# A change to a kernel

A Trainium2 kernel in Tile. Each change is traced through the code before it is run; then its result is given, and at the end why.

## The inputs

From the reference program:

~~~python
D_MODEL = 1024
BATCH = 1
SEQ = 512
DEPTH = 2
GRID_W = 64
NA_HEADS = 8
NA_HEAD_DIM = 64
NA_WIN_ROWS = 8
NA_WIN_COLS = 16
NA_WIDTH = NA_HEADS * NA_HEAD_DIM
MLA_HEADS = 8
MLA_Q_RANK = 384
MLA_KV_RANK = 256
MLA_NOPE_DIM = 64
MLA_ROPE_DIM = 32
MLA_V_DIM = 64
MLA_WIDTH = MLA_HEADS * MLA_V_DIM
ROPE_BASE = 10000.0
Q_BLOCK = 128
N_EXPERTS = 16
EC_CAPACITY = 2
EXPERT_FF = 1024
PLE_DIM = 256
RMS_EPS = 1e-6
IN_SPLITS = [NA_WIDTH, NA_WIDTH, NA_WIDTH, MLA_Q_RANK, MLA_KV_RANK, MLA_ROPE_DIM, D_MODEL, D_MODEL]
IN_COLS = sum(IN_SPLITS)
IN_CUTS = [int(c) for c in np.cumsum(IN_SPLITS)[:-1]]
kernel_name = "hybrid_na_mla_ec_moe_encoder"
_drawn_inputs = setup_inputs
def setup_inputs(seed: int = 0) -> dict:
    key = jax.random.key(seed)
    ks = jax.random.split(key, 24)
    def nrm(k, shape, scale):
        return jax.random.normal(k, shape, jnp.float32) * scale
    def gain(k, shape):
        return 1.0 + 0.01 * jax.random.normal(k, shape, jnp.float32)
    L, D = DEPTH, D_MODEL
    return {
        "x": nrm(ks[0], (BATCH, SEQ, D), 1.0),
        "p": nrm(ks[1], (DEPTH, BATCH, SEQ, PLE_DIM), 1.0),
        "norm_mix": gain(ks[2], (L, D)),
        "w_in": nrm(ks[3], (L, D, IN_COLS), D ** -0.5),
        "na_rpb": nrm(ks[4], (L, NA_HEADS, 2 * NA_WIN_ROWS - 1, 2 * NA_WIN_COLS - 1), 0.02),
        "mla_q_norm": gain(ks[5], (L, MLA_Q_RANK)),
        "mla_wq_up": nrm(ks[6], (L, MLA_Q_RANK, MLA_HEADS * (MLA_NOPE_DIM + MLA_ROPE_DIM)), MLA_Q_RANK ** -0.5),
        "mla_kv_norm": gain(ks[7], (L, MLA_KV_RANK)),
        "mla_wkv_up": nrm(ks[8], (L, MLA_KV_RANK, MLA_HEADS * (MLA_NOPE_DIM + MLA_V_DIM)), MLA_KV_RANK ** -0.5),
        "w_na_o": nrm(ks[9], (L, NA_WIDTH, D), NA_WIDTH ** -0.5),
        "w_mla_o": nrm(ks[10], (L, MLA_WIDTH, D), MLA_WIDTH ** -0.5),
        "w_out": nrm(ks[11], (L, D, D), D ** -0.5),
        "norm_moe": gain(ks[12], (L, D)),
        "w_router": nrm(ks[13], (L, D, N_EXPERTS), D ** -0.5),
        "moe_w1": nrm(ks[14], (L, N_EXPERTS, D, EXPERT_FF), D ** -0.5),
        "moe_w3": nrm(ks[15], (L, N_EXPERTS, D, EXPERT_FF), D ** -0.5),
        "moe_w2": nrm(ks[16], (L, N_EXPERTS, EXPERT_FF, D), EXPERT_FF ** -0.5),
        "norm_ple": gain(ks[17], (L, D)),
        "ple_gate_w": nrm(ks[18], (L, D, D), D ** -0.5),
        "ple_w": nrm(ks[19], (L, PLE_DIM, D), PLE_DIM ** -0.5),
        "norm_final": gain(ks[20], (D,)),
    }
def setup_inputs(seed=0):
    import zlib
    import numpy as np
    out = dict(_drawn_inputs(seed))
    spreads = {}
    factors = {'norm_mix': 8.0,
     'na_rpb': 8.0,
     'mla_q_norm': 8.0,
     'mla_kv_norm': 8.0,
     'norm_moe': 4.176,
     'norm_ple': 185.445,
     'norm_final': 200.0}
    for name, (base, spread) in spreads.items():
        noise = np.random.default_rng([zlib.crc32(name.encode()), seed]).standard_normal(out[name].shape)
        drawn = base * np.exp(spread * noise) if base else spread * noise
        out[name] = __import__('jax').numpy.asarray(drawn.astype(out[name].dtype))
    for name, factor in factors.items():
        out[name] = (out[name] * factor).astype(out[name].dtype)
    return out
~~~

## The kernel

This version passes the check below. Parts that the changes do not touch are left out, as marked.

~~~python
from contextlib import ExitStack
import ml_dtypes
import numpy as np
import concourse.bass as bass
import concourse.tile as tile
from concourse import mybir
from concourse._compat import with_exitstack
F32 = mybir.dt.float32
F32R = mybir.dt.float32r
I32 = mybir.dt.int32
BF16 = mybir.dt.bfloat16
AF = mybir.ActivationFunctionType
ALU = mybir.AluOpType
AX = mybir.AxisListType
PSUM = bass.MemoryType.PSUM
P = 128
D = 1024
S = 512
NE = 16
CAP = 64
NEARLY = 5
ONE = 4
NA_ = 6
RING = 15
EARLY_END = ONE * 12 - 4
GATHER_B = 8
BLOCKED = 4
PLE_AT = 13
SPL = 3
GATED = (3, 6)
GW, GH = 64, 8
EPS = 1e-6
WIN = ((0, 192), (64, 256), (192, 256), (320, 192))
MARGIN = (0, 64, 64, 64)
NCH = (2, 3, 3, 2)
FIRST = (0, 0, 1, 2)
BOFF = (0, 192, 192, 448)
SLOT = {(0, 0): 0, (0, 1): 1, (1, 0): 2, (1, 1): 3, (1, 2): 4, (2, 1): 5, (2, 2): 6, (2, 3): 7, (3, 2): 8, (3, 3): 9}
@with_exitstack
def trunk(ctx, tc, a, out, L=2, dbg=None):
    nc = tc.nc
    ve, sc, gp, pe = nc.vector, nc.scalar, nc.gpsimd, nc.tensor
    dma = nc.sync.dma_start
    const = ctx.enter_context(tc.tile_pool(name="const", bufs=1))
    small = ctx.enter_context(tc.tile_pool(name="small", bufs=6))
    s8 = ctx.enter_context(tc.tile_pool(name="s8", bufs=15))
    psA = ctx.enter_context(tc.tile_pool(name="psA", bufs=3, space=PSUM))
    psS = ctx.enter_context(tc.tile_pool(name="psS", bufs=2, space=PSUM))
    psT = ctx.enter_context(tc.tile_pool(name="psT", bufs=2, space=PSUM))
    psO = ctx.enter_context(tc.tile_pool(name="psO", bufs=1, space=PSUM))
    def slot(dt=F32, shape=(P, 4, S)):
        return s8.tile(list(shape), dt, tag="s8", name="s8")
    x = const.tile([P, 4, D], F32, name="x")
    def load_x(c):
        dma(x[:, c, :], a["x"][c * P:(c + 1) * P, :])
    load_x(0)
    def load(name):
        t = const.tile(list(a[name].shape), F32, name=name)
        dma(t, a[name])
        return t
    ident = load("ident")
    def acopy(o, i, scale=1.0):
        sc.activation(o, i, AF.Copy, scale=scale)
    def bc(ap, n):
        return ap.unsqueeze(2).to_broadcast([P, ap.shape[1], n])
    def rstd_of(ss, n, width):
        v = small.tile([P, n], F32, tag="rs_v", name="rs_v")
        ve.tensor_scalar(v, ss, 1.0 / width, EPS, ALU.mult, ALU.add)
        y = small.tile([P, n], F32, tag="rs_y", name="rs_y")
        t = small.tile([P, n], F32, tag="rs_t", name="rs_t")
        yi = y.bitcast(I32)
        ve.tensor_scalar(yi, v.bitcast(I32), 1, None, ALU.arith_shift_right)
        ve.tensor_scalar(yi, yi, -1, 0x5F3759DF, ALU.mult, ALU.add)
        h = small.tile([P, n], F32, tag="rs_h", name="rs_h")
        ve.tensor_scalar(h, v, -0.5, None, ALU.mult)
        for _ in range(3):
            if n == 1:
                ve.scalar_tensor_tensor(t, y, y, h, ALU.mult, ALU.mult)
            else:
                ve.tensor_tensor(t, y, y, ALU.mult)
                ve.tensor_tensor(t, t, h, ALU.mult)
            ve.scalar_tensor_tensor(y, t, 1.5, y, ALU.add, ALU.mult)
        return y
    def split(ps, h, lo):
        acopy(h, ps)
        ve.tensor_sub(lo, ps, h.bitcast(F32))
    def mm3(ps, pairs):
        n = 3 * len(pairs)
        i = 0
        for (sh, sl), (mh, ml) in pairs:
            for s_, m_ in ((sh, mh), (sh, ml), (sl, mh)):
                pe.matmul(ps, s_, m_, start=(i == 0), stop=(i == n - 1))
                i += 1
    first = True
    for l in range(L):
        w_in = a["w_in"][l]
        wst = ExitStack()
        wp = wst.enter_context(tc.tile_pool(name=f"w{l}", bufs=3, reuse_waits="tile"))
        def load_w(src, kc, n):
            raw = wp.tile([P, kc, n], F32, tag="raw", bufs=2, name="raw")
            d = dma(raw, src.rearrange("(k p) n -> p k n", p=P))
            wh = wp.tile([P, kc, n], F32R, tag="wh", name="wh")
            wl = wp.tile([P, kc, n], F32R, tag="wl", name="wl")
            acopy(wh, raw)
            ve.tensor_sub(wl, raw, wh.bitcast(F32))
            return wh, wl, d
        hh = [slot(F32R) for _ in range(2)]
        hl = [slot(F32R) for _ in range(2)]
        hT_h = [hh[k // 4][:, k % 4, :] for k in range(8)]
        hT_l = [hl[k // 4][:, k % 4, :] for k in range(8)]
        with tc.tile_pool(name=f"n{l}", bufs=2, side="right", reuse_waits="tile") as np_:
            grow = np_.tile([P, D], F32, bufs=1, name="grow")
            dma(grow, a["g_mix"][l])
            for c in range(4):
                if first and c:
                    load_x(c)
                ss = small.tile([P, 1], F32, tag="ss", name="ss")
                xn = np_.tile([P, D], F32, tag="xn", name="xn")
# ... lines 119 to 122 left out
                for q in range(2):
                    ps = psT.tile([P, 4, P], F32, tag="T", name="tp")
# ... lines 125 to 130 left out
        def w_cols(c0, n):
            return [load_w(w_in[i * 512:(i + 1) * 512, c0:c0 + n], 4, n) for i in range(2)]
        def tok_proj(c0, n, sink):
            w = w_cols(c0, n)
            for cc in range(2):
                ps = psA.tile([P, 2, 256], F32, tag="A", name="tokp")
                for j in range(2):
                    c = 2 * cc + j
                    mm3(ps[:, j, :n], [((hT_h[k][:, c * P:(c + 1) * P], hT_l[k][:, c * P:(c + 1) * P]),
                                        (w[k // 4][0][:, k % 4, :], w[k // 4][1][:, k % 4, :])) for k in range(8)])
                sink(2 * cc, ps)
        def t_proj(c0, sink):
            w = w_cols(c0, 256)
            for j in range(2):
                ps = psA.tile([P, S], F32, tag="A", name="tp_")
                mm3(ps, [((w[k // 4][0][:, k % 4, j * P:(j + 1) * P], w[k // 4][1][:, k % 4, j * P:(j + 1) * P]),
                          (hT_h[k], hT_l[k])) for k in range(8)])
                sink(j, ps)
        lt = ExitStack()
        lp = lt.enter_context(tc.tile_pool(name=f"lat{l}", bufs=1, side="right", reuse_waits="tile"))
        lat = lp.tile([P, 4, 704], F32, name="lat")
        tq = lp.tile([P, 2, S], F32, name="tq")
# ... lines 153 to 159 left out
            def halves(j):
                for i in range(2):
                    yield 2 * j + i, slice(64 * i, 64 * i + 64), slice(64 - 64 * i, 128 - 64 * i)
            def sink_q(j, ps):
                for i, r, o in halves(j):
                    acopy(q4[r, i, :], ps[r, :], 0.125)
                    ve.scalar_tensor_tensor(q4[o, i, :], ps[r, :], 0.125, q4[r, i, :].bitcast(F32), ALU.mult, ALU.subtract)
            def sink_k(j, ps):
                for i, r, o in halves(j):
                    acopy(k4[r, i, :], ps[r, :])
                    acopy(k4[o, i, :], ps[r, :])
                    ve.tensor_sub(kl[r, j, :], ps[r, :], k4[r, i, :].bitcast(F32))
# ... lines 172 to 174 left out
        ss = small.tile([P, 8], F32, tag="ss8", name="ss8")
        for c in range(4):
            junk = lp.tile([P, 384], F32, tag="junk", bufs=2, name="junk")
            sc.activation(junk, lat[:, c, 0:384], AF.Square, accum_out=ss[:, c:c + 1])
            junk = lp.tile([P, 384], F32, tag="junk", bufs=2, name="junk")
# ... lines 180 to 182 left out
        latn = lp.tile([P, 4, 640], F32, name="latn")
        kr = lp.tile([P, 4, 4, 32], F32, name="kr")
        t0 = lp.tile([P, 4, 32], F32, name="t0")
        t1 = lp.tile([P, 4, 32], F32, name="t1")
# ... lines 187 to 196 left out
        for k in range(5):
            ps = psT.tile([P, S], F32, tag="T", name="tp")
# ... lines 199 to 203 left out
        krT = psT.tile([P, S], F32, tag="T", name="krT")
# ... lines 205 to 209 left out
        for g in range(4):
            w = load_w(a["wq_up"][l][:, g * 256:(g + 1) * 256], 3, 256)
            for j in range(2):
                ps = psA.tile([P, S], F32, tag="A", name="qup")
# ... lines 214 to 220 left out
        for g in range(2):
            w = load_w(a["wkv_up"][l][:, g * 256:(g + 1) * 256], 2, 256)
            for j in range(2):
                ps = psA.tile([P, S], F32, tag="A", name="kup")
# ... lines 225 to 229 left out
        for g in range(2):
            w = load_w(a["wkv_up"][l][:, 512 + g * 256:512 + (g + 1) * 256], 2, 256)
            for cc in range(2):
                ps = psA.tile([P, 2, 256], F32, tag="A", name="vup")
# ... lines 234 to 240 left out
        def put_y(o, yh, yl):
            acopy(yh, o)
            ve.tensor_sub(yl, o, yh.bitcast(F32))
        with tc.tile_pool(name=f"mla{l}", bufs=2, side="right", reuse_waits="tile") as ap_:
            for pr in range(4):
                for half in range(2):
                    pts = []
                    for hh_ in range(2):
                        h = 2 * pr + hh_
                        pt = ap_.tile([P, 4, 256], F32, tag="pt", bufs=4, name="pt")
                        for cc in range(2):
                            c = 2 * half + cc
                            s = psS.tile([P, S], F32, tag="S", name="s")
                            pe.matmul(s, qx[h // 4][:, h % 4, c * P:(c + 1) * P], kx[h // 4][:, h % 4, :], start=True, stop=True)
                            nm = small.tile([P, 1], F32, tag="nm", name="nm")
                            ve.tensor_reduce(nm, s, AX.X, ALU.max, negate=True)
                            sm = small.tile([P, 1], F32, tag="sm", name="sm")
                            pr_ = ap_.tile([P, S], F32, tag="p", bufs=4, name="p")
                            sc.activation(pr_, s, AF.Exp, bias=nm, accum_out=sm)
                            rs = small.tile([P, 1], F32, tag="rs", name="rs")
                            ve.reciprocal(rs, sm)
                            gp.tensor_scalar(pr_, pr_, rs, 1.0, ALU.mult, ALU.mult)
                            tp = psT.tile([P, 4, P], F32, tag="T", name="tp")
# ... lines 264 to 267 left out
                    o = psO.tile([P, 256], F32, tag="O", name="o")
# ... lines 269 to 282 left out
        mp = mt.enter_context(tc.tile_pool(name=f"m{l}", bufs=3, side="right", reuse_waits="tile"))
        with tc.tile_pool(name=f"na{l}", bufs=2, side="right", reuse_waits="tile") as ap_:
            pad = [ap_.tile([P, NCH[c] * P], F32, tag=f"pad{c}", bufs=1, name=f"pad{c}") for c in range(4)]
            for b in pad:
                gp.memset(b, 0.0)
            for pr in range(4):
                pts = []
                for hh_ in range(2):
                    h = 2 * pr + hh_
                    r = slice(hh_ * 64, hh_ * 64 + 64)
                    bias = ap_.tile([P, 640], F32, tag="bias", name="bias")
                    sc.dma_start(bias, a["bias"][l, h])
                    pt = ap_.tile([P, 10, P], F32, tag="pt", bufs=3, name="pt")
                    for c in range(4):
                        k0, kn = WIN[c]
                        s = psS.tile([P, 256], F32, tag="S", name="s")
# ... lines 299 to 302 left out
                        sb = ap_.tile([P, 256], F32, tag="sb", bufs=3, name="sb")
                        nm = small.tile([P, 1], F32, tag="nm", name="nm")
                        ve.tensor_tensor_reduce(out=sb[:, :kn], in0=s[:, :kn], in1=bias[:, BOFF[c]:BOFF[c] + kn], scale=-1.0,
                                                scalar=3.0e38, op0=ALU.add, op1=ALU.min, accum_out=nm)
                        sm = small.tile([P, 1], F32, tag="sm", name="sm")
                        sc.activation(sb[:, :kn], sb[:, :kn], AF.Exp, scale=-1.0, bias=nm, accum_out=sm)
                        rs = small.tile([P, 1], F32, tag="rs", name="rs")
# ... lines 310 to 313 left out
                        tp = psT.tile([P, 3, P], F32, tag="T", name="tp")
# ... lines 315 to 319 left out
                o = psO.tile([P, S], F32, tag="O", name="o")
# ... lines 321 to 332 left out
        for br, (g0, wo, yh, yl) in enumerate(((2240, a["w_mla_o"][l], yb_h, yb_l), (3264, a["w_na_o"][l], ya_h, ya_l))):
            for g in range(4):
                sg = []
                def gate(j, ps):
                    t = mp.tile([P, S], F32, tag="sg", name="sg")
                    sc.activation(t, ps, AF.Tanh, scale=0.5)
                    sg.append(t)
                t_proj(g0 + g * 256, gate)
                w = load_w(wo[:, g * 256:(g + 1) * 256], 4, 256)
                for j in range(2):
                    m = 2 * g + j
                    ps = psA.tile([P, S], F32, tag="A", name="op")
# ... lines 345 to 357 left out
        rp = rt.enter_context(tc.tile_pool(name=f"r{l}", bufs=1, side="right", reuse_waits="tile"))
        lg = psO.tile([P, 4, NE], F32, tag="O", name="lg")
        ss = small.tile([P, 4, 4], F32, tag="ss16", name="ss16")
        gates = []
        for g in range(4):
            w = [load_w(a["w_out"][l][i * 512:(i + 1) * 512, g * 256:(g + 1) * 256], 4, 256) for i in range(2)]
            gates.append(w[1][2])
            for cc in range(2):
                ps = psA.tile([P, 2, 256], F32, tag="A", name="xo")
# ... lines 367 to 372 left out
                for c in (2 * cc, 2 * cc + 1):
                    junk = rp.tile([P, 256], F32, tag="junk", bufs=2, name="junk")
                    sc.activation(junk, x[:, c, g * 256:(g + 1) * 256], AF.Square, accum_out=ss[:, c, g:g + 1])
            for k in (2 * g, 2 * g + 1):
                ps = psT.tile([P, S], F32, tag="T", name="tp")
                for c in range(4):
                    pe.transpose(ps[:, c * P:(c + 1) * P], x[:, c, k * P:(k + 1) * P], ident)
                t = rp.tile([P, S], F32, tag="h2", bufs=3, name="h2")
# ... lines 381 to 384 left out
                for c in range(4):
                    pe.matmul(lg[:, c, :], t[:, c * P:(c + 1) * P], wr[:, l, k, :], start=(k == 0 and c == 0),
                              stop=(k == 7), skip_group_check=True)
        rt.close()
        wst.close()
        if dbg and l == 0:
            dma(dbg["x1"].rearrange("(c p) d -> p c d", p=P), x)
        et = ExitStack()
        ep = et.enter_context(tc.tile_pool(name=f"e{l}", bufs=2, reuse_waits="tile"))
        rt = ExitStack()
        rp = rt.enter_context(tc.tile_pool(name=f"g{l}", bufs=1, side="right", reuse_waits="tile"))
        kt = ExitStack()
        kp = kt.enter_context(tc.tile_pool(name=f"k{l}", bufs=1, side="right", reuse_waits="tile"))
        ft = ExitStack()
        fw = ft.enter_context(tc.tile_pool(name=f"f{l}", bufs=NEARLY, reuse_waits="tile"))
        nw = [0]
        def w_tile(src):
            i = nw[0]
            nw[0] += 1
            early = (i - 12) % (RING + NEARLY) < NEARLY and 12 <= i < EARLY_END
            gate_dma = gates[1 + (i >= GATED[0]) + (i >= GATED[1])]
            t = (fw if early else s8).tile([P, 2, D], F32, tag="w" if early else "s8", name="w")
            with tc.issue_after(gate_dma.ins):
                dma(t, src.rearrange("(k p) n -> p k n", p=P))
            return t
        before = kp.tile([P, 4, S], BF16, name="before")
        sc.dma_start(before, a["before"])
        s4_ = small.tile([P, 4], F32, tag="s4_", name="s4_")
        ve.tensor_reduce(s4_, ss, AX.X, ALU.add)
        rx = rstd_of(s4_, 4, D)
        lgs = ep.tile([P, 4, NE], F32, bufs=1, name="lgs")
        aff = ep.tile([P, 4, NE], F32, bufs=1, name="aff")
        pos = ep.tile([P, 4, NE], F32, bufs=1, name="pos")
        ve.tensor_tensor(lgs, lg, bc(rx, NE), ALU.mult)
        nm = small.tile([P, 4], F32, tag="nm4", name="nm4")
        ve.tensor_reduce(nm, lgs, AX.X, ALU.max, negate=True)
        ve.tensor_tensor(lgs, lgs, bc(nm, NE), ALU.add)
        sc.activation(lgs, lgs, AF.Exp)
        sm = small.tile([P, 4], F32, tag="sm4", name="sm4")
        ve.tensor_reduce(sm, lgs, AX.X, ALU.add)
        ve.reciprocal(sm, sm)
        ve.tensor_tensor(aff, lgs, bc(sm, NE), ALU.mult)
        rowp = psT.tile([P, S], F32, tag="T", name="rowp")
        for c in range(4):
            pe.matmul(rowp[:, c * P:(c + 1) * P], aff[:, c, 0:1].to_broadcast([P, P]), ident, start=(c == 0), stop=(c == 3), skip_group_check=True)
        junk = kp.tile([P, S], F32, tag="row", bufs=3, name="junk")
        rank = small.tile([P, 2, 4], F32, tag="ss16", name="rank")
        for c in range(4):
            ve.tensor_scalar(junk, rowp, aff[:, c, 0:1], 1.0, ALU.is_gt, ALU.add, accum_out=rank[:, 0, c:c + 1])
            ve.scalar_tensor_tensor(junk, rowp, aff[:, c, 0:1], before[:, c, :], ALU.is_equal, ALU.mult, accum_out=rank[:, 1, c:c + 1])
        pos0 = ep.tile([P, 4], F32, bufs=1, name="pos0")
        ve.tensor_tensor(pos0, rank[:, 0, :], rank[:, 1, :], ALU.add)
        g_moe = gains[:, 1, l, :]
        def gather_one(e):
            s0 = rp.tile([P, 4, CAP], F32, tag="s0", bufs=2, name="s0")
            for c in range(4):
                at = pos[:, c, e:e + 1] if e else pos0[:, c:c + 1]
                ve.tensor_scalar(s0[:, c, :], iota, at, rx[:, c:c + 1], ALU.is_equal, ALU.mult)
            xt = rp.tile([P, S], F32, tag="xt", name="xt")
            xg = rp.tile([P, 4, 2, CAP], F32, tag="xg0", bufs=2, name="xg0")
            g2 = g_moe.rearrange("p (h j) -> p j h", h=2)
            n = 1 if e else 2
            w = S // n
            for i in range(n):
                ps = psS.tile([P, w], F32, tag="S", name="gat")
                for c in range(4):
                    for hf in range(2):
                        pe.matmul(ps[hf * 64:(hf + 1) * 64, :], s0[:, c, :], x[:, c, hf * S + i * w:hf * S + (i + 1) * w],
                                  start=(c == 0), stop=(c == 3))
                xv = xt[:, i * w:(i + 1) * w]
                acopy(xv[:, 0:256], ps[:, 0:256])
                if w > 256:
                    ve.tensor_copy(xv[:, 256:], ps[:, 256:])
                m = w // P
                ps = psT.tile([P, m, 2, CAP], F32, tag="T", name="tp")
                for j in range(m):
                    pe.transpose(ps[:, j].rearrange("p a b -> p (a b)"), xv[:, j * P:(j + 1) * P], ident)
                ve.tensor_tensor(xg[:, m * i:m * i + m], ps, g2[:, m * i:m * i + m].unsqueeze(3).to_broadcast([P, m, 2, CAP]), ALU.mult)
            return lambda k: xg[:, k % 4, k // 4, :]
        xg = gather_one(0)
        aT = psT.tile([P, S], F32, tag="T", name="aT")
        for c in range(4):
            pe.transpose(aT[:NE, c * P:(c + 1) * P], aff[:, c, :], ident)
        def row():
            return kp.tile([NE, S], F32, tag="row", bufs=3, name="row")
        cur = row()
        ve.tensor_copy(cur.rearrange("e (r c) -> e r c", r=GH), aT[:NE, :].rearrange("e (c r) -> e r c", r=GH))
        for _ in range(CAP // 8):
            m8 = kp.tile([NE, 8], F32, tag="m8", bufs=2, name="m8")
# ... lines 474 to 479 left out
        cs = row()
        ve.tensor_tensor_scan(cs, sel, sel, 0.0, ALU.add, ALU.max)
        ps1 = row()
        ve.tensor_tensor(ps1.rearrange("e (c r) -> e r c", r=GH), cs.rearrange("e (r c) -> e r c", r=GH),
                         sel.rearrange("e (r c) -> e r c", r=GH), ALU.mult)
        pT = psT.tile([P, 4, NE], F32, tag="T", name="pT")
        for c in range(4):
            pe.transpose(pT[:, c, :], ps1[:, c * P:(c + 1) * P], ident[:NE, :NE])
        ve.tensor_copy(pos, pT)
        ve.tensor_copy(pos[:, :, 0], pos0)
        if dbg and l == 0:
            dma(dbg["pos"], pos.rearrange("p c e -> p (c e)"))
            dma(dbg["aff"], aff.rearrange("p c e -> p (c e)"))
        kt.close()
        def where(pr):
            sv = qp.tile([P, 4, 2, CAP], F32, tag="oh", bufs=4, name="sv")
            for c in range(4):
                ve.tensor_tensor(sv[:, c], bc(pos[:, c, 2 * pr:2 * pr + 2], CAP), iota.unsqueeze(1).to_broadcast([P, 2, CAP]), ALU.is_equal)
            ps = psT.tile([P, S], F32, tag="T", name="tp")
            for c in range(4):
                pe.transpose(ps[:, c * P:(c + 1) * P], sv[:, c].rearrange("p a b -> p (a b)"), ident)
            svT = qp.tile([P, S], F32R, tag="svT", bufs=(NE - BLOCKED) // 2, name="svT")
            acopy(svT, ps)
            ps = psT.tile([P, 2], F32, tag="T", name="val")
            for c in range(4):
                pe.matmul(ps, sv[:, c].rearrange("p a b -> p (a b)"), aff[:, c, 2 * pr:2 * pr + 2], start=(c == 0), stop=(c == 3))
            val = small.tile([P, 1], F32, tag="ss", name="val")
            for ee in range(2):
                r = slice(ee * CAP, (ee + 1) * CAP)
                ve.tensor_scalar(val[r, :], ps[r, ee:ee + 1], 0.5, None, ALU.mult)
            return svT, val
        def gather(pool, e0, n):
            xg = pool.tile([P, 8, n * CAP], F32, tag="xg", bufs=1, name="xg")
            s = ga.tile([P, 4, n, CAP], F32R, tag="sel", bufs=1, name="sel")
            for c in range(4):
                ve.tensor_tensor(s[:, c], bc(pos[:, c, e0:e0 + n], CAP), iota.unsqueeze(1).to_broadcast([P, n, CAP]), ALU.is_equal)
            for k in range(8):
                xh = ga.tile([P, 4, P], F32R, tag="xh", name="xh")
                xl = ga.tile([P, 4, P], F32R, tag="xl", name="xl")
                for c in range(4):
                    xv = x[:, c, k * P:(k + 1) * P]
                    sc.activation(xh[:, c, :], xv, AF.Identity, scale=rx[:, c:c + 1])
                    ve.scalar_tensor_tensor(xl[:, c, :], xv, rx[:, c:c + 1], xh[:, c, :].bitcast(F32), ALU.mult, ALU.subtract)
                ps = psS.tile([P, n * CAP], F32, tag="S", name="gat")
                for i in range(8):
                    pe.matmul(ps, (xh if i % 2 == 0 else xl)[:, i // 2, :], s[:, i // 2].rearrange("p a b -> p (a b)"),
                              start=(i == 0), stop=(i == 7))
                if k % 2:
                    sc.activation(xg[:, k, :], ps, AF.Identity, scale=g_moe[:, k:k + 1])
                else:
                    ve.tensor_scalar(xg[:, k, :], ps, g_moe[:, k:k + 1], None, ALU.mult)
            return xg
        def hidden(e, xg, new=None):
            t13 = []
            for wsrc in (a["moe_w1"], a["moe_w3"]):
                ps = psA.tile([P, S], F32, tag="A", name="t13")
                for k in range(8):
                    if k % 2 == 0:
                        w = w_tile(wsrc[l, e][k * P:(k + 2) * P, :])
                    for hf in range(2):
                        products.append(pe.matmul(ps[hf * 64:(hf + 1) * 64, :], xg(k), w[:, k % 2, hf * S:(hf + 1) * S],
                                                  start=(k == 0), stop=(k == 7)))
                t13.append(ps)
            u = ep.tile([P, S], F32, tag="u", bufs=1, name="u")
            sc.activation(u, t13[0], AF.Tanh, scale=0.5)
            ve.scalar_tensor_tensor(u, u, 1.0, t13[0], ALU.add, ALU.mult)
            ve.tensor_tensor(u, u, t13[1], ALU.mult)
            tp = psT.tile([P, 4, 2, CAP], F32, tag="T", name="gT")
            for q in range(4):
                pe.transpose(tp[:, q].rearrange("p a b -> p (a b)"), u[:, q * P:(q + 1) * P], ident)
            gT = new() if new else ep.tile([P, 4, 2, CAP], F32, tag="gT", name="gT")
            acopy(gT, tp)
            return gT
        def down(e, gT, ob):
            po = psA.tile([P, S], F32, tag="A", name="po")
            for k in range(8):
                if k % 2 == 0:
                    w = w_tile(a["moe_w2"][l, e][k * P:(k + 2) * P, :])
                for hf in range(2):
                    pe.matmul(po[hf * 64:(hf + 1) * 64, :], gT[:, k % 4, k // 4, :], w[:, k % 2, hf * S:(hf + 1) * S],
                              start=(k == 0), stop=(k == 7))
            r = slice(e % 2 * 64, e % 2 * 64 + 64)
            acopy(ob[r, 0:S], po[0:64, :])
            ve.tensor_copy(ob[r, S:D], po[64:128, :])
        def scatter(pr, ob):
            svT, val = where(pr)
            for hf in range(2):
                oh = qp.tile([P, S], F32R, tag="oh", bufs=4, name="oh")
                ol = qp.tile([P, S], F32R, tag="oh", bufs=4, name="ol")
                o = ob[:, hf * S:(hf + 1) * S]
                sc.activation(oh, o, AF.Identity, scale=val)
                ve.scalar_tensor_tensor(ol, o, val, oh.bitcast(F32), ALU.mult, ALU.subtract)
                for c in range(4):
                    ps = psS.tile([P, S], F32, tag="S", name="sca")
                    pe.matmul(ps, svT[:, c * P:(c + 1) * P], oh, start=True, stop=False)
                    pe.matmul(ps, svT[:, c * P:(c + 1) * P], ol, start=False, stop=True)
                    xv = x[:, c, hf * S:(hf + 1) * S]
                    ve.tensor_tensor(xv, ps, xv, ALU.add)
        obs, products = [], []
        def outputs():
            t = s8.tile([P, 2, D], F32, tag="s8", name="ob")
            obs.extend((t[:, 0, :], t[:, 1, :]))
        for e in range(ONE):
            gT = hidden(e, xg)
            if e % 4 == 0:
                outputs()
            if e < ONE - 1:
                with tc.issue_after(products[-1].ins):
                    xg = gather_one(e + 1)
            else:
                ft.close()
                qt = ExitStack()
                qp = qt.enter_context(tc.tile_pool(name=f"q{l}", bufs=2, reuse_waits="tile"))
                gt = ExitStack()
                ga = gt.enter_context(tc.tile_pool(name=f"ga{l}", bufs=2, reuse_waits="tile"))
            down(e, gT, obs[e // 2])
        xgA = gather(ga, ONE, NA_)
        rt.close()
        st, xt_, pt_ = ExitStack(), ExitStack(), ExitStack()
        gTs, pw = [], []
        def load_s(src, k=4):
            raw, h = slot(), slot(F32R)
            lo = slot(F32R) if k == 4 else h[:, k:2 * k, :]
            dma(raw[:, 0:k, :], src.rearrange("(k p) n -> p k n", p=P))
            for i in range(0, k, 2):
                acopy(h[:, i:i + 2, :], raw[:, i:i + 2, :])
                ve.tensor_sub(lo[:, i:i + 2, :], raw[:, i:i + 2, :], h[:, i:i + 2, :].bitcast(F32))
            return h, lo
        room = []
        def kept():
            if not room:
                t = slot(F32, (P, 4, 4, 2, CAP))
                room.extend(t[:, i] for i in range(4))
            return room.pop(0)
        for e in range(ONE, NE):
            if e % 4 == 0 and e < BLOCKED:
                outputs()
            if e == GATHER_B:
                xgB = gather(xt_.enter_context(tc.tile_pool(name=f"x{l}", bufs=1, side="right", reuse_waits="tile")), ONE + NA_, NE - ONE - NA_)
            if e == ONE + NA_:
                gt.close()
                pp = pt_.enter_context(tc.tile_pool(name=f"ple{l}", bufs=2, reuse_waits="tile"))
            i = (e - ONE) % NA_
            xg = xgA if e < ONE + NA_ else xgB
            gT = hidden(e, lambda k: xg[:, k, i * CAP:(i + 1) * CAP], kept if e >= BLOCKED else None)
            if e < BLOCKED:
                down(e, gT, obs[e // 2])
            else:
                gTs.append(gT)
            if e == GATHER_B:
# ... lines 630 to 633 left out
            if e == PLE_AT:
                pT_ = load_s(a["p"][l], 2)
                for hf in range(2):
                    w = load_s(a["ple_w"][l][:, hf * S:(hf + 1) * S], 2)
                    pw.append(pp.tile([P, 4, S], F32, tag="pw", name="pw"))
                    for c in range(4):
                        ps = psO.tile([P, S], F32, tag="O", name="pw")
# ... lines 641 to 644 left out
        hp_ = st.enter_context(tc.tile_pool(name=f"hp{l}", bufs=16, side="right", reuse_waits="tile"))
        pairs = range(BLOCKED // 2, NE // 2)
        wheres = [where(pr) for pr in pairs]
        ss = small.tile([P, 4, 4], F32, tag="ss16", name="ss16")
        G = [slot() for _ in range(2)]
        def load_wg(q):
            raw, h, lo = slot(F32, (P, 2, D)), slot(F32R, (P, 2, D)), slot(F32R, (P, 2, D))
            dma(raw, a["ple_gate_w"][l][q * 256:(q + 1) * 256, :].rearrange("(k p) n -> p k n", p=P))
            for k in range(2):
                g = gains[:, 2, l, 2 * q + k:2 * q + k + 1]
                sc.activation(h[:, k, :], raw[:, k, :], AF.Identity, scale=g)
                ve.scalar_tensor_tensor(lo[:, k, :], raw[:, k, :], g, h[:, k, :].bitcast(F32), ALU.mult, ALU.subtract)
            return h, lo
        def product(hps, w, c, hf):
            ps = psA.tile([P, S], F32, tag="A", name="pg")
            hp, cols = hps[c], slice(hf * S, (hf + 1) * S)
            mm3(ps, [((hp[0][:, k, :], hp[1][:, k, :]), (w[0][:, k, cols], w[1][:, k, cols])) for k in range(2)])
            return ps
        todo = []
        for q in range(4):
            cols = slice(q * 256, (q + 1) * 256)
            parts = []
            for n, pr in enumerate(pairs):
                if n == len(pairs) - 2:
                    wg = load_wg(q)
                po = psA.tile([P, 256], F32, tag="A", name="po")
                ws = []
                for ee in range(2):
                    w = slot(F32, (P, 8, 256))
                    dma(w, a["moe_w2"][l, 2 * pr + ee][:, cols].rearrange("(k p) n -> p k n", p=P))
                    ws.append(w)
                for k in range(8):
                    for ee in range(2):
                        pe.matmul(po[ee * CAP:(ee + 1) * CAP, :], gTs[2 * n + ee][:, k % 4, k // 4, :], ws[ee][:, k, :],
                                  start=(k == 0), stop=(k == 7))
                for _ in range(-(-len(todo) // (len(pairs) - n))):
                    todo.pop(0)()
                o = qp.tile([P, 2, 256], F32R, tag="oh", bufs=4, name="oh")
                sT, val = wheres[n]
                sc.activation(o[:, 0, :], po, AF.Identity, scale=val)
                ve.scalar_tensor_tensor(o[:, 1, :], po, val, o[:, 0, :].bitcast(F32), ALU.mult, ALU.subtract)
                parts += [(sT, o[:, i, :]) for i in range(2)]
                if n % 2 == 0 and n < len(pairs) - 1:
                    continue
                for c in range(0, 4, 2):
                    ps = psS.tile([P, 2, 256], F32, tag="S", name="sca")
                    for j in range(2):
                        for i, (sT, o) in enumerate(parts):
                            pe.matmul(ps[:, j, :], sT[:, (c + j) * P:(c + j + 1) * P], o, start=(i == 0), stop=(i == len(parts) - 1))
                    ve.tensor_tensor(x[:, c:c + 2, cols], ps, x[:, c:c + 2, cols], ALU.add)
                parts = []
            for c in range(4):
                junk = pp.tile([P, S], F32, tag="spl", bufs=SPL, name="junk")
                sc.activation(junk[:, 0:256], x[:, c, cols], AF.Square, accum_out=ss[:, c, q:q + 1])
            if q == 3:
                s4_ = small.tile([P, 4], F32, tag="s4_", name="s4_")
                ve.tensor_reduce(s4_, ss, AX.X, ALU.add)
                r = rstd_of(s4_, 4, D)
                r2 = small.tile([P, 4], F32, tag="s4_", name="s4_")
                ve.tensor_scalar(r2, r, 0.5, None, ALU.mult)
            hps = []
            for c in range(4):
                ps = psT.tile([P, 2, P], F32, tag="T", name="tp")
                for k in range(2):
                    pe.transpose(ps[:, k, :], x[:, c, (2 * q + k) * P:(2 * q + k + 1) * P], ident)
                hp = [hp_.tile([P, 2, P], F32R, tag="hp", name="hp") for _ in range(2)]
                split(ps, *hp)
                hps.append(hp)
            def partial(c, hf, q=q, hps=hps, wg=wg):
                ps, g = product(hps, wg, c, hf), G[hf][:, c, :]
                if q == 0:
                    acopy(g, ps)
                else:
                    ve.tensor_tensor(g, ps, g, ALU.add)
            todo = [lambda c=c, hf=hf, f=partial: f(c, hf) for hf in range(2) for c in range(4)]
        last = l == L - 1
        if last:
            gf = slot()[:, 0:2, :].rearrange("p a b -> p (a b)")
            dma(gf, a["g_final"])
        ts = [slot() for _ in range(2)]
        for c in range(4):
            for hf in range(2):
                ps = product(hps, wg, c, hf)
                t = ts[hf][:, c, :]
                ve.tensor_tensor(t, ps, G[hf][:, c, :], ALU.add)
                sc.activation(t, t, AF.Tanh, scale=r2[:, c:c + 1])
                ve.scalar_tensor_tensor(t, t, 1.0, pw[hf][:, c, :], ALU.add, ALU.mult)
                xv = x[:, c, hf * S:(hf + 1) * S]
                gp.tensor_tensor(xv, xv, t, ALU.add)
            if last:
                ss1 = small.tile([P, 1], F32, tag="ss", name="ss")
                t = slot()[:, 0:2, :].rearrange("p a b -> p (a b)")
                sc.activation(t, x[:, c, :], AF.Square, accum_out=ss1)
                r = rstd_of(ss1, 1, D)
                ve.scalar_tensor_tensor(t, x[:, c, :], r, gf, ALU.mult, ALU.mult)
                dma(out[c * P:(c + 1) * P, :], t)
        st.close()
        pt_.close()
        qt.close()
        et.close()
def _grid(a, axis):
    s = a.shape
    a = a.reshape(s[:axis] + (GH, GW) + s[axis + 1:])
    a = np.swapaxes(a, axis, axis + 1)
    return np.ascontiguousarray(a.reshape(s))
def _constants():
    f = np.float32
    t = np.arange(S)
    row, col = t % GH, t // GH
    freqs = (1.0 / (10000.0 ** (np.arange(0, 16, 2, dtype=f) / f(16)))).astype(f)
    cos, sin = [], []
    for pos in (row, col):
        ang = (pos.astype(f)[:, None] * freqs[None, :]).astype(f)
        co, si = np.cos(ang).astype(f), np.sin(ang).astype(f)
        cos += [co, co]
        sin += [-si, si]
    cos, sin = np.concatenate(cos, 1), np.concatenate(sin, 1)
    scale = f(96 ** -0.5)
    one = np.full((64, S), scale, f)
    ca, sa = (cos * scale).T.astype(f), (sin * scale).T.astype(f)
    tq = np.stack([np.concatenate([one, ca, sa]), np.concatenate([ca, sa, one])], 1)
    tk = np.stack([cos, sin], 1).reshape(4, P, 2, 32).transpose(1, 0, 2, 3)
    seq = row * GW + col
    before = (seq[None, :] < seq[:, None]).astype(ml_dtypes.bfloat16)
    return {
        "before": np.ascontiguousarray(before.reshape(4, P, S).transpose(1, 0, 2)),
        "ident": np.eye(P, dtype=f),
        "tq": np.ascontiguousarray(tq),
        "tk": np.ascontiguousarray(tk),
        "iota": np.tile(np.arange(1, CAP + 1, dtype=f), (P, 1)),
    }
def _swap(w):
    s = w.shape
    return w.reshape(s[:-1] + (2, 2, 8))[..., ::-1, :].reshape(s)
def _bias_index():
    idx = np.full((P, 640), 15 * 31, np.int64)
# ... lines 781 to 791 left out
def _layout(inputs):
    i = {k: np.asarray(v) for k, v in inputs.items()}
    L = i["w_in"].shape[0]
# ... lines 795 to 819 left out
def kernel(**inputs):
# ... lines 821 to 825 left out
    for name, v in arrays.items():
        aps[name] = nc.dram_tensor(f"in_{name}_dram", v.shape, mybir.dt.from_np(v.dtype), kind="ExternalInput").ap()
        maps[f"in_{name}_dram"] = v
    out = nc.dram_tensor("out_0_dram", (S, D), F32, kind="ExternalOutput").ap()
# ... lines 830 to 835 left out
~~~

## The check

Each version is built for the chip and then run in the instruction-level simulator with its race detector on. The run must end, and the outputs must be finite and agree with the reference within bounds. A version can fail by a data race, a semaphore race, a deadlock, NaN or inf, wrong values, a read of memory that it has not written, or a refusal by the build. The simulator fills memory that was never written with NaN and refuses most reads of bytes that still belong to an earlier tile. Tile gives a tile its slot at its first write; tiles of one tag take their slots in the order in which the code first writes them, while other ready work may be reordered; a deadlock over slots is found when the kernel is built. The race detector takes semaphore waits and drains, with what follows from them, as order. Queue order serves between TensorE's matmuls and transposes, except in the row-tile case below; on another engine it does not order a compute instruction's write after an earlier compute instruction's read, whatever the distance. It also counts as data races, when nothing orders them, two engines on one PSUM bank and 32-partition quadrant, reads included; two matmuls from different row tiles of one tiling mode into one bank and quadrant; and two Pool instructions in which different Q7 cores both read or both write the same 16 partitions, the cores being counted from each operand's start partition. A wait on an engine's compute instruction covers its earlier compute instructions. Most reads of SBUF or PSUM bytes last written under another tensor's name are refused, padding included.

## Change 1, to the kernel above

~~~diff
--- before.py
+++ after.py
@@ -22,11 +22,19 @@
 ONE = 4
 NA_ = 6
 RING = 15
-EARLY_END = ONE * 12 - 4
+BLOCKED = 4
+EARLY_END = ONE * 8 + min(ONE, BLOCKED) * 4 - 4
 GATHER_B = 8
-BLOCKED = 4
 PLE_AT = 13
 SPL = 3
+EF = 2
+CHAIN = 32
+START = 11
+WARM = (3,)
+HP = True
+ON_POOL = (0, 1, 2, 3, 4, 5, 6, 7)
+OHB = 3
+OVER = (6, 4, 4, 4)
 GATED = (3, 6)
 GW, GH = 64, 8
 EPS = 1e-6
@@ -63,24 +71,35 @@
         sc.activation(o, i, AF.Copy, scale=scale)
     def bc(ap, n):
         return ap.unsqueeze(2).to_broadcast([P, ap.shape[1], n])
-    def rstd_of(ss, n, width):
-        v = small.tile([P, n], F32, tag="rs_v", name="rs_v")
-        ve.tensor_scalar(v, ss, 1.0 / width, EPS, ALU.mult, ALU.add)
+    def rstd_of(ss, n, width, scale=1.0):
+        with tc.high_priority() if HP else ExitStack():
+            return rstd_of_(ss, n, width, scale)
+    def rstd_of_(ss, n, width, scale):
+        h = small.tile([P, n], F32, tag="rs_h", name="rs_h")
+        f = -0.5 / 1.5 ** 6 / scale ** 2
+        ve.tensor_scalar(h, ss, f / width, f * EPS, ALU.mult, ALU.add)
         y = small.tile([P, n], F32, tag="rs_y", name="rs_y")
         t = small.tile([P, n], F32, tag="rs_t", name="rs_t")
-        yi = y.bitcast(I32)
-        ve.tensor_scalar(yi, v.bitcast(I32), 1, None, ALU.arith_shift_right)
-        ve.tensor_scalar(yi, yi, -1, 0x5F3759DF, ALU.mult, ALU.add)
-        h = small.tile([P, n], F32, tag="rs_h", name="rs_h")
-        ve.tensor_scalar(h, v, -0.5, None, ALU.mult)
-        for _ in range(3):
+        a_ = small.tile([P, n], F32, tag="rs_a", name="rs_a")
+        def step(t):
             if n == 1:
                 ve.scalar_tensor_tensor(t, y, y, h, ALU.mult, ALU.mult)
             else:
                 ve.tensor_tensor(t, y, y, ALU.mult)
                 ve.tensor_tensor(t, t, h, ALU.mult)
-            ve.scalar_tensor_tensor(y, t, 1.5, y, ALU.add, ALU.mult)
+        ve.tensor_scalar(y.bitcast(I32), h.bitcast(I32), -0.5, float(0x5F3759DF - (1 << 22) - (1 << 30)), ALU.mult, ALU.add)
+        step(t)
+        ve.scalar_tensor_tensor(a_, t, 5 / 3, t, ALU.add, ALU.mult)
+        ve.scalar_tensor_tensor(y, a_, 1.25, y, ALU.add, ALU.mult)
+        step(t)
+        ve.scalar_tensor_tensor(y, t, 2 / 3, y, ALU.add, ALU.mult)
         return y
+    def warm(n, after):
+        if n:
+            ps = psO.tile([P, S], F32, tag="O", name="warm")
+            with tc.issue_after(after.ins):
+                for _ in range(n):
+                    pe.matmul(ps, ident, x[:, 0, 0:S], start=True, stop=True)
     def split(ps, h, lo):
         acopy(h, ps)
         ve.tensor_sub(lo, ps, h.bitcast(F32))
@@ -396,16 +415,21 @@
         kt = ExitStack()
         kp = kt.enter_context(tc.tile_pool(name=f"k{l}", bufs=1, side="right", reuse_waits="tile"))
         ft = ExitStack()
-        fw = ft.enter_context(tc.tile_pool(name=f"f{l}", bufs=NEARLY, reuse_waits="tile"))
-        nw = [0]
+        fw = ft.enter_context(tc.tile_pool(name=f"f{l}", bufs=NEARLY - EF, reuse_waits="tile"))
+        fw2 = ft.enter_context(tc.tile_pool(name=f"ff{l}", bufs=EF, reuse_waits="tile"))
+        nw = [0, None]
         def w_tile(src):
             i = nw[0]
             nw[0] += 1
-            early = (i - 12) % (RING + NEARLY) < NEARLY and 12 <= i < EARLY_END
-            gate_dma = gates[1 + (i >= GATED[0]) + (i >= GATED[1])]
-            t = (fw if early else s8).tile([P, 2, D], F32, tag="w" if early else "s8", name="w")
-            with tc.issue_after(gate_dma.ins):
-                dma(t, src.rearrange("(k p) n -> p k n", p=P))
+            j = (i - START) % (RING + NEARLY)
+            early = j < NEARLY and START <= i < EARLY_END
+            if i in (0,) + GATED:
+                nw[1] = gates[1 + (i >= GATED[0]) + (i >= GATED[1])]
+            t = ((fw2 if j < EF else fw) if early else s8).tile([P, 2, D], F32, tag="w" if early else "s8", name="w")
+            with tc.issue_after(nw[1].ins):
+                d = dma(t, src.rearrange("(k p) n -> p k n", p=P))
+                if START <= i < CHAIN:
+                    nw[1] = d
             return t
         before = kp.tile([P, 4, S], BF16, name="before")
         sc.dma_start(before, a["before"])
@@ -424,16 +448,23 @@
         ve.tensor_reduce(sm, lgs, AX.X, ALU.add)
         ve.reciprocal(sm, sm)
         ve.tensor_tensor(aff, lgs, bc(sm, NE), ALU.mult)
-        rowp = psT.tile([P, S], F32, tag="T", name="rowp")
-        for c in range(4):
-            pe.matmul(rowp[:, c * P:(c + 1) * P], aff[:, c, 0:1].to_broadcast([P, P]), ident, start=(c == 0), stop=(c == 3), skip_group_check=True)
+        rowp = []
+        for _ in range(2):
+            rowp.append(psT.tile([P, S], F32, tag="T", name="rowp"))
+            for c in range(4):
+                m = pe.matmul(rowp[-1][:, c * P:(c + 1) * P], aff[:, c, 0:1].to_broadcast([P, P]), ident, start=(c == 0), stop=(c == 3), skip_group_check=True)
+        warm(WARM[0], m)
+        na = small.tile([P, 4], F32, tag="nm4", name="na")
+        ve.tensor_scalar(na, aff[:, :, 0], -2.0 ** 60, None, ALU.mult)
         junk = kp.tile([P, S], F32, tag="row", bufs=3, name="junk")
+        junk2 = kp.tile([P, S], F32, tag="row", bufs=3, name="junk2")
         rank = small.tile([P, 2, 4], F32, tag="ss16", name="rank")
         for c in range(4):
-            ve.tensor_scalar(junk, rowp, aff[:, c, 0:1], 1.0, ALU.is_gt, ALU.add, accum_out=rank[:, 0, c:c + 1])
-            ve.scalar_tensor_tensor(junk, rowp, aff[:, c, 0:1], before[:, c, :], ALU.is_equal, ALU.mult, accum_out=rank[:, 1, c:c + 1])
+            ve.scalar_tensor_tensor(junk, rowp[0], aff[:, c, 0:1], before[:, c, :], ALU.is_equal, ALU.mult, accum_out=rank[:, 0, c:c + 1])
+            sc.activation(junk2, rowp[1], AF.Sign, scale=2.0 ** 60, bias=na[:, c:c + 1], accum_out=rank[:, 1, c:c + 1])
         pos0 = ep.tile([P, 4], F32, bufs=1, name="pos0")
-        ve.tensor_tensor(pos0, rank[:, 0, :], rank[:, 1, :], ALU.add)
+        ve.tensor_scalar(pos0, rank[:, 1, :], 0.5, S / 2 + 1.0, ALU.mult, ALU.add)
+        ve.tensor_tensor(pos0, pos0, rank[:, 0, :], ALU.add)
         g_moe = gains[:, 1, l, :]
         def gather_one(e):
             s0 = rp.tile([P, 4, CAP], F32, tag="s0", bufs=2, name="s0")
@@ -492,7 +523,7 @@
             dma(dbg["aff"], aff.rearrange("p c e -> p (c e)"))
         kt.close()
         def where(pr):
-            sv = qp.tile([P, 4, 2, CAP], F32, tag="oh", bufs=4, name="sv")
+            sv = qp.tile([P, 4, 2, CAP], F32, tag="oh", bufs=OHB, name="sv")
             for c in range(4):
                 ve.tensor_tensor(sv[:, c], bc(pos[:, c, 2 * pr:2 * pr + 2], CAP), iota.unsqueeze(1).to_broadcast([P, 2, CAP]), ALU.is_equal)
             ps = psT.tile([P, S], F32, tag="T", name="tp")
@@ -503,7 +534,7 @@
             ps = psT.tile([P, 2], F32, tag="T", name="val")
             for c in range(4):
                 pe.matmul(ps, sv[:, c].rearrange("p a b -> p (a b)"), aff[:, c, 2 * pr:2 * pr + 2], start=(c == 0), stop=(c == 3))
-            val = small.tile([P, 1], F32, tag="ss", name="val")
+            val = qp.tile([P, 1], F32, tag="val", bufs=(NE - BLOCKED) // 2, name="val")
             for ee in range(2):
                 r = slice(ee * CAP, (ee + 1) * CAP)
                 ve.tensor_scalar(val[r, :], ps[r, ee:ee + 1], 0.5, None, ALU.mult)
@@ -564,8 +595,8 @@
         def scatter(pr, ob):
             svT, val = where(pr)
             for hf in range(2):
-                oh = qp.tile([P, S], F32R, tag="oh", bufs=4, name="oh")
-                ol = qp.tile([P, S], F32R, tag="oh", bufs=4, name="ol")
+                oh = qp.tile([P, S], F32R, tag="oh", bufs=OHB, name="oh")
+                ol = qp.tile([P, S], F32R, tag="oh", bufs=OHB, name="ol")
                 o = ob[:, hf * S:(hf + 1) * S]
                 sc.activation(oh, o, AF.Identity, scale=val)
                 ve.scalar_tensor_tensor(ol, o, val, oh.bitcast(F32), ALU.mult, ALU.subtract)
@@ -579,9 +610,16 @@
         def outputs():
             t = s8.tile([P, 2, D], F32, tag="s8", name="ob")
             obs.extend((t[:, 0, :], t[:, 1, :]))
+        room = []
+        def kept():
+            if not room:
+                t = slot(F32, (P, 4, 4, 2, CAP))
+                room.extend(t[:, i] for i in range(4))
+            return room.pop(0)
+        gTs, pw = [], []
         for e in range(ONE):
-            gT = hidden(e, xg)
-            if e % 4 == 0:
+            gT = hidden(e, xg, kept if e >= BLOCKED else None)
+            if e % 4 == 0 and e < BLOCKED:
                 outputs()
             if e < ONE - 1:
                 with tc.issue_after(products[-1].ins):
@@ -592,11 +630,13 @@
                 qp = qt.enter_context(tc.tile_pool(name=f"q{l}", bufs=2, reuse_waits="tile"))
                 gt = ExitStack()
                 ga = gt.enter_context(tc.tile_pool(name=f"ga{l}", bufs=2, reuse_waits="tile"))
-            down(e, gT, obs[e // 2])
+            if e < BLOCKED:
+                down(e, gT, obs[e // 2])
+            else:
+                gTs.append(gT)
         xgA = gather(ga, ONE, NA_)
         rt.close()
         st, xt_, pt_ = ExitStack(), ExitStack(), ExitStack()
-        gTs, pw = [], []
         def load_s(src, k=4):
             raw, h = slot(), slot(F32R)
             lo = slot(F32R) if k == 4 else h[:, k:2 * k, :]
@@ -605,12 +645,6 @@
                 acopy(h[:, i:i + 2, :], raw[:, i:i + 2, :])
                 ve.tensor_sub(lo[:, i:i + 2, :], raw[:, i:i + 2, :], h[:, i:i + 2, :].bitcast(F32))
             return h, lo
-        room = []
-        def kept():
-            if not room:
-                t = slot(F32, (P, 4, 4, 2, CAP))
-                room.extend(t[:, i] for i in range(4))
-            return room.pop(0)
         for e in range(ONE, NE):
             if e % 4 == 0 and e < BLOCKED:
                 outputs()
@@ -677,9 +711,9 @@
                     for ee in range(2):
                         pe.matmul(po[ee * CAP:(ee + 1) * CAP, :], gTs[2 * n + ee][:, k % 4, k // 4, :], ws[ee][:, k, :],
                                   start=(k == 0), stop=(k == 7))
-                for _ in range(-(-len(todo) // (len(pairs) - n))):
+                for _ in range(-(-len(todo) // max(OVER[q] - n, 1))):
                     todo.pop(0)()
-                o = qp.tile([P, 2, 256], F32R, tag="oh", bufs=4, name="oh")
+                o = qp.tile([P, 2, 256], F32R, tag="oh", bufs=OHB, name="oh")
                 sT, val = wheres[n]
                 sc.activation(o[:, 0, :], po, AF.Identity, scale=val)
                 ve.scalar_tensor_tensor(o[:, 1, :], po, val, o[:, 0, :].bitcast(F32), ALU.mult, ALU.subtract)
@@ -699,9 +733,7 @@
             if q == 3:
                 s4_ = small.tile([P, 4], F32, tag="s4_", name="s4_")
                 ve.tensor_reduce(s4_, ss, AX.X, ALU.add)
-                r = rstd_of(s4_, 4, D)
-                r2 = small.tile([P, 4], F32, tag="s4_", name="s4_")
-                ve.tensor_scalar(r2, r, 0.5, None, ALU.mult)
+                r2 = rstd_of(s4_, 4, D, 0.5)
             hps = []
             for c in range(4):
                 ps = psT.tile([P, 2, P], F32, tag="T", name="tp")
@@ -730,7 +762,7 @@
                 sc.activation(t, t, AF.Tanh, scale=r2[:, c:c + 1])
                 ve.scalar_tensor_tensor(t, t, 1.0, pw[hf][:, c, :], ALU.add, ALU.mult)
                 xv = x[:, c, hf * S:(hf + 1) * S]
-                gp.tensor_tensor(xv, xv, t, ALU.add)
+                (gp if 2 * c + hf in ON_POOL else ve).tensor_tensor(xv, xv, t, ALU.add)
             if last:
                 ss1 = small.tile([P, 1], F32, tag="ss", name="ss")
                 t = slot()[:, 0:2, :].rearrange("p a b -> p (a b)")
@@ -765,7 +797,7 @@
     tq = np.stack([np.concatenate([one, ca, sa]), np.concatenate([ca, sa, one])], 1)
     tk = np.stack([cos, sin], 1).reshape(4, P, 2, 32).transpose(1, 0, 2, 3)
     seq = row * GW + col
-    before = (seq[None, :] < seq[:, None]).astype(ml_dtypes.bfloat16)
+    before = ((seq[None, :] < seq[:, None]) - 0.5).astype(ml_dtypes.bfloat16)
     return {
         "before": np.ascontiguousarray(before.reshape(4, P, S).transpose(1, 0, 2)),
         "ident": np.eye(P, dtype=f),
~~~

### Trace

1. Diff in order.
 - Constants: `EARLY_END` rewritten, `START`, `CHAIN`, `EF`, `OHB`, `OVER`, `ON_POOL` and others added.
 - `rstd_of`: new iteration, tags rs_h/rs_y/rs_t/rs_a, rs_v gone, high priority.
 - `warm`: PE matmuls into psO tag "O".
 - `w_tile`: early pool split into fw (3) and fw2 (2), DMAs chained.
 - Rank of expert 0: two `rowp` banks, `na`, `junk2`, `AF.Sign` on ACT, `before` shifted by 0.5.
 - qp tag "oh" from 4 to 3 slots; `val` moved from small "ss" to qp "val".
 - `kept`, `gTs`, `pw` moved earlier.
 - `todo` draining by `OVER`; `r2` straight from `rstd_of`; the residual add chosen by `ON_POOL`.

2. `rstd_of` seed. `f = -0.5 / 1.5 ** 6 / scale ** 2`, so h = -0.5v', with v' = v/(1.5^6·scale²). Does the bit trick survive a negative h? The signed word of h is B(|h|) - 2^31; times -0.5 gives 2^30 - B(|h|)/2. Since B(|h|) = B(v') - 2^23, this is 2^30 + 2^22 - B(v')/2. The added constant subtracts 2^22 and 2^30, leaving 0x5F3759DF - B(v')/2, the usual seed. The Trainium skill says VectorE computes in fp32, so integers near 10^9 round by up to about 64, a relative error near 10^-5 in a seed already off by 3%. Harmless.

3. `rstd_of` steps. At the root t = -0.5: (t + 5/3)·t + 1.25 = 2/3, and 1.25 + (5/3)t + t² is the third-order factor 1.875 + 2.5t + 1.5t² divided by 1.5. Seed error 0.034 falls to about 1e-4. Next t = -0.5w/2.25, and t + 2/3 is the Newton factor over 2.25; error about 1.5e-8. The total divisor 1.5·2.25 = 1.5^3 cancels rsqrt(v') = 1.5^3·scale·rsqrt(v). The result is scale·rsqrt(v), so `rstd_of(s4_, 4, D, 0.5)` equals the old `r2`. All of h is written before its bitcast read, y before `step`, a_ before its use.

4. Small slots. `r2` now lives in rs_y (6 slots) instead of s4_. In the last layer four `rstd_of(ss1, 1, D)` calls follow while r2 is live: five of six. `rx` is held through the gathers, and its last reader precedes r2's readers. No cycle. rs_a replaces rs_v, so the size is level.

5. `warm`. psO has one slot; could `lg` still be in it? `lg` is last read by `ve.tensor_tensor(lgs, lg, ...)`. The warm matmuls are queued behind `m`, which reads `aff`, computed from `lgs`; the slot is handed over through the release of lg anyway. Three fp32 matmuls of 512 columns fill one bank, written only by PE in order, and nothing reads it. They read `x` and `ident`, both written by then; later writes to x get their wait from the tile's history. The next "O" tile is again written first by PE.

6. Rank arithmetic. Old position: 1 + #greater + #(equal and before). New: rank1 = gt - lt, and rank0 = eqbefore - eq/2 because `before` is ±0.5. With gt + lt + eq = 512, 0.5·rank1 + 257 + rank0 = 256 + (gt-lt)/2 + 1 + eqbefore - eq/2 = gt + eqbefore + 1. It matches, self included. Is the sign exact? Scaling by 2^60 only moves the exponent for softmax values, so bias plus scaled input is zero exactly at equality. Should rowp differ from aff in its own entry, upward gives +1 over the true rank and downward 0, as the old formula did. ±0.5 is exact in bf16, and a numpy bool array minus 0.5 is legal.

7. Rank buffers and banks. Both psT slots hold `rowp[0]` and `rowp[1]`; DVE reads one, ACT the other, so these two readers share no bank. Neither needs a third T slot to finish; `gather_one(0)` takes a slot after release and needs pos0 first. `rank[:, 0]` and `rank[:, 1]` are different bytes, each written by one engine; pos0 waits on both. junk and junk2 take two of three "row" slots and `cur` the third; the later rows find the first two released. Lines 474 to 479 are left out; junk2 is dead before anything there can need its slot. `na` in nm4 has six slots and is written before ACT reads it.

8. `w_tile` indices. EARLY_END = 32 + 16 - 4 = 44, as before. Early tiles: i = 11..15 and 31..35; j<2 puts 11, 12, 31, 32 in fw2, and 13–15, 33–35 in fw: exactly 2 and 3 slots, reused once. `ft.close()` follows `hidden(3)`, whose last index is 43, so no later tile enters those pools. Gates: i=0 sets gates[1], 3 gates[2], 6 gates[3], as before; d11..d31 then chain and i ≥ 32 follows d31.

9. Can the chain deadlock on s8? Take all 15 slots at the start of the experts. w0..w10 take 11, `ob` one (first written in down(0)), w16..w18 three. w19..w29 take the slots of w0..w10, freed by hidden(0) and down(0); w30 takes w16's, freed in hidden(1), whose tiles w12..w19 are issued earlier in the chain. w31 needs w11's slot, freed in down(0). Each chained DMA waits only for consumers of earlier-numbered tiles, and gathers depend on no later DMA. d11..d15 also wait for the old weight pool, whose readers need none of these tiles. No cycle.

10. "oh" with 3 slots. In `scatter`: sv, then oh and ol; the second half's oh needs sv's slot, released after where's matmuls. In the final loop two `o` tiles are live across n=0,1, then n=2 uses the third and n=3 a freed one. The largest simultaneous need is 2, so three suffice.

11. `val`: (16-4)/2 = 6 slots. The two scatter values (call sites in lines 630 to 633, left out) come first, then six wheres live together; they fill the six slots once the scatters finish, just like svT. Both 64-row halves are written before `scale=val` is read.

12. `OVER`. At q=0 todo is empty. At q=1: 8 entries, ceil(8/4)=2, then 6/3=2, 4/2=2, 2/1=2; n=4,5 pop none. All eight are done before the next `todo`; `wg` is bound as a default, so the load at n=4 cannot replace it. psA holds po plus two products: 3 slots.

13. Moved definitions: with ONE = BLOCKED = 4, `kept` is never used in the first loop, so order and contents stay. `ON_POOL` holds 0..7, so Pool does every add as before.

14. Forecast. Nothing traced breaks. The riskiest new access is ACT's read of rowp beside DVE's, closed by `rowp.append(psT.tile(...))` giving each reader its own bank; the next is the DMA chain, closed by the count in step 9. What remains is the builder's treatment of `tc.high_priority()` and of float immediates on int32 views, which the code does not show failing. A pass is expected.

Verdict before the run: it passes the check (chance of passing: 86 in 100).

### Result

The version passed the check.

## Why change 1 passed

A near version deadlocked:

~~~text
DeadlockException: Deadlock detected!
Tile val_6001 (needed by I-6002, InstTensorScalarPtr from kernel.py::512) is waiting for a slot of tag 'ss' of pool 'small' (bufs=5); all of that tag's slots are held by val_5901, val_5921, val_5941, val_5961, val_5981.
If the tiles on a line above must be live at the same time, raise bufs= for their tag or give some of them another tag.
  line 834, in kernel: with tile.TileContext(nc, schedule_with_timeline_sim=True) as tc:
~~~

From that version to this one (the hunks that bear on the fault; 15 others are left out):

~~~diff
--- before.py
+++ after.py
@@ -44,5 +51,5 @@
     dma = nc.sync.dma_start
     const = ctx.enter_context(tc.tile_pool(name="const", bufs=1))
-    small = ctx.enter_context(tc.tile_pool(name="small", bufs=5))
+    small = ctx.enter_context(tc.tile_pool(name="small", bufs=6))
     s8 = ctx.enter_context(tc.tile_pool(name="s8", bufs=15))
     psA = ctx.enter_context(tc.tile_pool(name="psA", bufs=3, space=PSUM))
@@ -507,5 +535,5 @@
             for c in range(4):
                 pe.matmul(ps, sv[:, c].rearrange("p a b -> p (a b)"), aff[:, c, 2 * pr:2 * pr + 2], start=(c == 0), stop=(c == 3))
-            val = small.tile([P, 1], F32, tag="ss", name="val")
+            val = qp.tile([P, 1], F32, tag="val", bufs=(NE - BLOCKED) // 2, name="val")
             for ee in range(2):
                 r = slice(ee * CAP, (ee + 1) * CAP)
~~~

The place most easily broken is `wheres = [where(pr) for pr in pairs]`. `pairs` runs from `BLOCKED // 2` = 2 to `NE // 2` = 8, so six `val` tiles are first written before the loop over `q` reads any. That loop reads each one through `scale=val` in all four quarters, so none of the six can be released early.

The passing version gives them their own tag: `val = qp.tile([P, 1], F32, tag="val", bufs=(NE - BLOCKED) // 2, name="val")`, which is 12 // 2 = 6 slots, the same number as `svT`.

The near version kept `val` in tag `ss` of `small` and opened that pool with `bufs=5`. Its message names the result: five `val` tiles hold every slot, and `val_6001`, the sixth, waits at an `InstTensorScalarPtr`, which fits `ve.tensor_scalar(val[r, :], ...)`. The last reads of the five held tiles, in the fourth quarter, write `o` tiles of tag `oh`, which take their slots in code order behind the first quarter's `o` that needs the sixth `val`, so no slot can come free.

The rule, from the message, is that tiles live at the same time need as many slots as there are tiles. The kernel before the change kept `val` in `ss` too, and was protected by `bufs=6` on `small`. This version has both that count and the separate tag; the new tag with `bufs=5` on `small` is not run.

The trace in hindsight. Step 11 decided it: six slots from (16-4)/2 against six `where` results live together, the very count on which the near version stopped.

Step 4 counts one call too many: the last reader of `r2`, the `Tanh` of `c` = 3, comes before the fourth `rstd_of(ss1, 1, D)`, so three calls follow while `r2` is live, which is four of six slots; the overcount is harmless. The other numbered steps hold up. The recount gives `EARLY_END` 44, early tiles 11 to 15 and 31 to 35, fifteen `s8` slots filled by w0 to w10, `ob` and w16 to w18, and four pops of two from `todo`.

Step 11 placed the scatter calls in left-out lines, and step 7 left part of the selection loop unseen. Step 14 left two doubts open, `tc.high_priority()` and the float immediates on int32 views; the build and the simulator accept both, which does not settle the chip.

To carry over. When a change moves a small tile to another tag or alters a pool's `bufs`, count how many of those tiles a list comprehension keeps live before their first reader, and compare that with the slots of the tag.
